# A change to a kernel

A Trainium2 kernel in Tile for eight cores. Each change is traced through the code before it is run; then its result is given, and at the end why.

## The inputs

From the reference program:

~~~python
D_MODEL = 1024
BATCH = 1
SEQ = 512
DEPTH = 1
D_MIX = D_MODEL
N_DN_HEADS = 4
DN_HEAD_DIM = 128
D_DN = N_DN_HEADS * DN_HEAD_DIM
CONV_K = 4
CHUNK = 64
POOL_WINDOWS = (2, 4, 8, 16)
N_POOL_GROUPS = len(POOL_WINDOWS)
D_POOL = D_MIX - D_DN
POOL_GROUP_DIM = D_POOL // N_POOL_GROUPS
D_IN_PROJ = 4 * D_DN + 2 * N_DN_HEADS + D_POOL
SPLITS = (3 * D_DN, 4 * D_DN, 4 * D_DN + N_DN_HEADS, 4 * D_DN + 2 * N_DN_HEADS)
N_EXPERTS = 32
TOP_K = 4
D_EXPERT = D_MODEL
SWIGLU_LIMIT = 7.0
SWIGLU_ALPHA = 1.702
MOE_BLOCK = 256
RMS_EPS = 1e-6
L2_EPS = 1e-6
kernel_name = 'hybrid_deltanet_pool_moe_block'
_drawn_inputs = setup_float32
def setup_float32(seed: int = 0) -> dict:
    key = jax.random.key(0)
    ks = jax.random.split(key, 18)
    L = DEPTH
    f32 = jnp.float32
    def nrm(k, shape, scale):
        return jax.random.normal(k, shape, f32) * scale
    x = nrm(ks[0], (BATCH, SEQ, D_MODEL), 1.0)
    attn_norm_w = 1.0 + nrm(ks[1], (L, D_MODEL), 0.02)
    w_in = nrm(ks[2], (L, D_MODEL, D_IN_PROJ), D_MODEL ** -0.5)
    conv_w = nrm(ks[3], (L, CONV_K, 3 * D_DN), CONV_K ** -0.5)
    a_log = jnp.log(jax.random.uniform(ks[4], (L, N_DN_HEADS), f32, 1.0, 16.0))
    dt = jnp.exp(jax.random.uniform(ks[5], (L, N_DN_HEADS), f32, math.log(1e-3), math.log(1e-1)))
    dt_bias = dt + jnp.log(-jnp.expm1(-dt))
    dn_norm_w = 1.0 + nrm(ks[6], (L, DN_HEAD_DIM), 0.02)
    pool_w = nrm(ks[7], (L, N_POOL_GROUPS, POOL_GROUP_DIM, POOL_GROUP_DIM), POOL_GROUP_DIM ** -0.5)
    pool_scale = 1.0 + nrm(ks[8], (L, D_POOL), 0.1)
    w_out = nrm(ks[9], (L, D_MIX, D_MODEL), D_MIX ** -0.5)
    ffn_norm_w = 1.0 + nrm(ks[10], (L, D_MODEL), 0.02)
    w_router = nrm(ks[11], (L, D_MODEL, N_EXPERTS), D_MODEL ** -0.5)
    b_router = nrm(ks[12], (L, N_EXPERTS), 0.01)
    w_gate_up = nrm(ks[13], (L, N_EXPERTS, D_MODEL, 2 * D_EXPERT), D_MODEL ** -0.5)
    b_gate_up = nrm(ks[14], (L, N_EXPERTS, 2 * D_EXPERT), 0.01)
    w_down = nrm(ks[15], (L, N_EXPERTS, D_EXPERT, D_MODEL), D_EXPERT ** -0.5)
    b_down = nrm(ks[16], (L, N_EXPERTS, D_MODEL), 0.01)
    final_norm_w = 1.0 + nrm(ks[17], (D_MODEL,), 0.02)
    return {'x': x, 'attn_norm_w': attn_norm_w, 'w_in': w_in, 'conv_w': conv_w,
            'a_log': a_log, 'dt_bias': dt_bias, 'dn_norm_w': dn_norm_w,
            'pool_w': pool_w, 'pool_scale': pool_scale, 'w_out': w_out,
            'ffn_norm_w': ffn_norm_w, 'w_router': w_router, 'b_router': b_router,
            'w_gate_up': w_gate_up, 'b_gate_up': b_gate_up, 'w_down': w_down,
            'b_down': b_down, 'final_norm_w': final_norm_w}
def setup_float32(seed=0):
    import zlib
    import numpy as np
    out = dict(_drawn_inputs(seed))
    spreads = {}
    factors = {'b_gate_up': 8.0, 'b_down': 8.0, 'final_norm_w': 2.871}
    for name, (base, spread) in spreads.items():
        noise = np.random.default_rng([zlib.crc32(name.encode()), seed]).standard_normal(out[name].shape)
        drawn = base * np.exp(spread * noise) if base else spread * noise
        out[name] = __import__('jax').numpy.asarray(drawn.astype(out[name].dtype))
    for name, factor in factors.items():
        out[name] = (out[name] * factor).astype(out[name].dtype)
    return out
def setup_inputs():
    return {k: jnp.asarray(v).astype(jnp.bfloat16) for k, v in setup_float32(0).items()}
~~~

## The kernel

This version passes the check below. Parts that the changes do not touch are left out, as marked.

~~~python
import numpy as np
import concourse.bass as bass
from concourse import masks, mybir
F32 = mybir.dt.float32
F16 = mybir.dt.float16
BF = mybir.dt.bfloat16
I32 = mybir.dt.int32
AF = mybir.ActivationFunctionType
ALU = mybir.AluOpType
ALL = ("core_a", "core_b", "hbm")
CAP = 128
NEG = -1.0e30
# ... lines 13 to 39 left out
def kernel(tc, ins, outs):
    nc = tc.nc
    G8 = [list(range(8))]
# ... lines 43 to 47 left out
    es = ExitStack()
    with es:
        es.enter_context(tc.manual_schedule())
        sb = es.enter_context(tc.sbuf_pool(name="sb", bufs=1))
        ps = es.enter_context(tc.psum_pool(name="ps", bufs=8))
        cur = [0]
        total = 196 * 1024
        def at(shape, dt, name, offset):
            return sb.tile(shape, dt, name=name, offset=offset)
        K = 1024
# ... lines 58 to 80 left out
        def psum(shape, dt=F32, name="pt"):
            return ps.tile(shape, dt, name=name, tag="ps")
# ... lines 83 to 86 left out
        ident, tri_lt, bigM, bigQ, iota1, ones16 = (cd[:, i, :] for i in range(6))
# ... lines 88 to 109 left out
        x1 = keep([64, 1024], F32, "x1")
# ... lines 111 to 114 left out
        idb = keep([128, 128], BF, "idb")
# ... lines 116 to 153 left out
        def ld(out, in_, after=None):
# ... lines 155 to 163 left out
        def load_gu(e, part=range(16), after=None):
# ... lines 165 to 170 left out
        dn = [None] * 4
        def load_dn(e, part=range(8), after=None):
            if dn[e] is None:
                dn[e] = at([128, 8, 1024], BF, f"dn{e}", OFF_DN[e % 2])
            for q in part:
                ld(dn[e][:, q, :], dnw[0, e, q * 128:(q + 1) * 128, :], after)
                after = None
        def load_dn3():
            dn[3] = at([128, 8, 1024], BF, "dn3", OFF_DN[1])
            for q in range(4):
                c = slice(q * 256, (q + 1) * 256)
                ld(dn[3][:, :, c], dnw[0, 3, :, c].rearrange("(k p) c -> p k c", p=128))
# ... lines 183 to 217 left out
        def heat(n, width=512):
            pw = psum([128, 512], F32, "heat")
# ... lines 220 to 225 left out
        id32 = keep([64, 64], F32, "id32")
        id16 = dnp([128, 128], F16, "id16")
        nc.vector.tensor_copy(id16[:], idb[:])
        nc.vector.tensor_copy(id32[:], idb[0:64, 0:64])
# ... lines 230 to 236 left out
        pts = [pt2[k // 2][:, k % 2] for k in range(8)]
# ... lines 238 to 249 left out
        def tr(f):
            for k in range(8):
                nc.tensor.transpose(pts[k][:, f, :], xt[:, f, k * 128:(k + 1) * 128], idb[:])
        def hev(k, eng):
            src = pts[k].rearrange("p a b -> p (a b)")
            if eng == "v":
                nc.vector.tensor_scalar(out=hT[:, k, :], in0=src, scalar1=aT[:, k:k + 1], scalar2=None, op0=ALU.mult)
            else:
                nc.scalar.activation(hT[:, k, :], src, AF.Copy, scale=aT[:, k:k + 1])
        def split(dst, src):
            nc.vector.tensor_copy(dst[:, 0, :], src)
            nc.vector.tensor_tensor(out=dst[:, 1, :], in0=src, in1=dst[:, 0, :], op=ALU.subtract)
# ... lines 262 to 267 left out
        nc.tensor.transpose(pa[:], vecA[:], idb[0:8, 0:8])
# ... lines 269 to 272 left out
        nc.scalar.activation(rx[:], ss[:, 0:4], AF.Ln, scale=1.0 / 1024, bias=cb[:, 0:1])
        nc.scalar.activation(rx[:], rx[:], AF.Exp, scale=-0.5)
# ... lines 275 to 287 left out
        def inproj(n, pt, ks):
            for k in ks:
# ... lines 290 to 301 left out
        def silu_act(n, pc, steps=range(3)):
            w = sg32[n]
            if 0 in steps:
                nc.scalar.activation(w[:], pc[:], AF.Exp, scale=-1.0)
            if 1 in steps:
                nc.scalar.activation(w[:], w[:], AF.Ln, bias=cb[:, 1:2])
            if 2 in steps:
                nc.scalar.activation(w[:], w[:], AF.Exp, scale=-1.0)
# ... lines 310 to 318 left out
        def l2_act(n, pq):
            nc.scalar.activation(sg32[n][:], pq[:], AF.Ln, bias=cb[:, 0:1])
            nc.scalar.activation(rt[n][:], sg32[n][:], AF.Exp, scale=-0.5, bias=cb[:, 2:3] if n == "q" else cb[:, 3:4])
# ... lines 322 to 325 left out
        nc.tensor.transpose(pv[:], vec[:], idb[0:12, 0:12])
# ... lines 327 to 333 left out
        nc.scalar.activation(rxrow[:], pRx[:], AF.Copy)
# ... lines 335 to 352 left out
        nc.vector.tensor_copy(ba[:, :, 0:1], bar[:, :, bass.ds(hsel, 1)])
        nc.vector.tensor_scalar(out=sv(4), in0=bar[:, :, bass.ds(hsel + 4, 1)].rearrange("p a b -> p (a b)"),
                                scalar1=scf[:, 1:2], scalar2=None, op0=ALU.add)
# ... lines 356 to 360 left out
        nc.vector.scalar_tensor_tensor(out=sv(4), in0=sv(4), scalar=0.0, in1=sv(3), op0=ALU.max, op1=ALU.add)
# ... lines 362 to 369 left out
        nc.vector.tensor_tensor(out=nlb, in0=nlb, in1=sv(0), op=ALU.add)
# ... lines 371 to 377 left out
        def rowsum(dst, big, cr=range(4)):
            for c in cr:
                if big is not None:
                    nc.tensor.matmul(C(dst, c), lhsT=ident, rhs=big, start=True, stop=False)
                for a in range(2):
                    nc.tensor.matmul(C(dst, c), lhsT=gbc[:, 4 * a + c, :], rhs=tri_le, start=(big is None and a == 0),
# ... lines 384 to 388 left out
        nc.vector.tensor_tensor(out=sv(11), in0=gcum, in1=nlb, op=ALU.subtract)
        nc.vector.tensor_tensor(out=sv(7), in0=gtot, in1=gcum, op=ALU.subtract)
# ... lines 391 to 402 left out
        def decay_rows(i):
            for c in range(2 * i, 2 * i + 2):
                nc.scalar.activation(D[:, c, :], C(pM, c), AF.Exp, scale=-1.0, bias=s4[:, 11, c:c + 1])
# ... lines 406 to 415 left out
        nc.scalar.activation(sv(13), nlb, AF.Exp, scale=-1.0)
# ... lines 417 to 433 left out
        def evac(i, dst, src):
            if i == 0:
                nc.vector.tensor_copy(dst, src)
            else:
                nc.scalar.activation(dst, src, AF.Copy)
        def mm(i, pairs, name, n=128):
            pt = psum([128, 2, n], F32, name)
            for j in range(2):
                for a, (l, r) in enumerate(pairs):
                    nc.tensor.matmul(pt[:, j, :], lhsT=ident if l is None else l[:, j, :],
                                     rhs=ident if r is None else r[:, j, :], start=(a == 0), stop=(a == len(pairs) - 1))
# ... lines 445 to 451 left out
        for i in range(2):
            for j in range(2):
                nc.tensor.transpose(pt8[i][:, j, :], M8[i][:, j, :], ident)
# ... lines 455 to 459 left out
        for i in range(2):
            nc.gpsimd.tensor_tensor(out=IB8[i][:], in0=B8[i][:], in1=bc2(ident), op=ALU.add)
# ... lines 462 to 487 left out
        for c in range(4):
            nc.tensor.transpose(ptk[:, c, :], C(kn, c), ident)
# ... lines 490 to 510 left out
        for c in range(4):
            nc.scalar.activation(kd[:, c, :], ptk[:, c, :], AF.Copy, scale=s4[:, 9, c:c + 1])
# ... lines 513 to 515 left out
        for i, w in enumerate((1, 2, 4, 8)):
            t = dnp([128, 528], F16, f"pw{i}")
# ... lines 518 to 520 left out
            nc.gpsimd.tensor_tensor(out=t[:, 16:528], in0=a[:, 16:528], in1=a[:, 16 - w:528 - w], op=ALU.add)
# ... lines 522 to 543 left out
        first = True
        for i in range(2):
            pt = psum([128, 2, 128], F32, "pw")
            for j in range(2):
                c = 2 * i + j
                nc.tensor.matmul(pU[:, c, :], lhsT=NN[i][:, j, :], rhs=X3[i][:, j, 128:192], start=first, stop=False,
                                 skip_group_check=True)
                first = False
                nc.tensor.matmul(pU[:, c, :], lhsT=ident, rhs=X1[i][:, j, 128:192], start=False, stop=True,
                                 skip_group_check=True)
            for j in range(2):
                nc.tensor.matmul(pt[:, j, :], lhsT=X3[i][:, j, 0:128], rhs=NN[i][:, j, :], start=True, stop=False)
                nc.tensor.matmul(pt[:, j, :], lhsT=X1[i][:, j, 0:128], rhs=ident, start=False, stop=True)
            wT[i] = dnp([128, 2, 128], F16, f"wT{i}")
            nc.scalar.activation(wT[i][:], pt[:], AF.Copy)
        mixT = at([128, 512], F16, "mixT", 128 * K)
        pw2 = psum([128, 9], BF, "pw2")
        nc.tensor.transpose(pw2[:], vecB[:], idb[0:9, 0:9])
# ... lines 562 to 564 left out
        nc.tensor.transpose(pb[:], bgr[:], idb[0:64, 0:64])
        nc.vector.tensor_copy(bgT[:], pb[:])
        nc.gpsimd.tensor_scalar(out=bgT1[:], in0=bgT[:], scalar1=1.0, scalar2=None, op0=ALU.add)
        nc.gpsimd.tensor_tensor(out=wrf[:], in0=wr[:], in1=fT[:].unsqueeze(2).to_broadcast([128, 8, 32]), op=ALU.mult)
        mr = at([128, 8, 64], F16, "mr", 131 * K)
        sr = at([64, 8, 64], F32, "sr", 132 * K)
        es1 = ExitStack()
        cc = es1.enter_context(tc.collective(replica_groups=G8, shared_outs=[mr[:], sr[:]], sems=1))
# ... lines 573 to 575 left out
        ssb = at([64, 512], F32, "ssb", 129 * K)
        S = None
        def tail(c, vn, S):
            oc = slice(c * 128, (c + 1) * 128)
            if c > 0:
                nc.tensor.matmul(pO[:, oc], lhsT=S[:], rhs=C(qe, c), start=False, stop=False, skip_group_check=True)
            nc.tensor.matmul(pO[:, oc], lhsT=vn[:], rhs=C(QK, c), start=(c == 0), stop=True, skip_group_check=True)
            nc.scalar.activation(osq[:, oc], pO[:, oc], AF.Square)
            last = nc.vector.scalar_tensor_tensor(out=mixT[0:64, oc], in0=pO[:, oc], scalar=dT[0:64, 0:1], in1=s2["v"][0:64, oc],
                                           op0=ALU.mult, op1=ALU.mult)
            nc.tensor.matmul(pss[:, oc], lhsT=onesb[0:64, 0:64], rhs=osq[:, oc], start=True, stop=True)
            nc.scalar.activation(ssb[:, oc], pss[:, oc], AF.Copy)
            return last
# ... lines 589 to 595 left out
        for c in range(4):
            i, j = divmod(c, 2)
            if c > 0:
                nc.tensor.matmul(pU[:, c, :], lhsT=wT[i][:, j, :], rhs=S[:], start=False, stop=True, skip_group_check=True)
            vn = dnp([128, 64], F16, f"vn{c}")
            nc.vector.tensor_copy(vn[:], pU[:, c, :])
            Sc = S
            if c < 3:
                pS = psum([128, 64], F32, "pS")
                nc.tensor.matmul(pS[:], lhsT=kd[:, c, :], rhs=vn[:], start=True, stop=True)
                S = dnp([128, 64], F16, f"S{c}")
                if c == 0:
                    nc.vector.tensor_copy(S[:], pS[:])
                else:
                    nc.vector.scalar_tensor_tensor(out=S[:], in0=Sc[:], scalar=gt[:, c:c + 1], in1=pS[:],
                                                   op0=ALU.mult, op1=ALU.add)
            if c == 0:
                pool_mm(2)
            last = tail(c, vn, Sc)
            if c == 0:
                pool_mm(3)
                nc.scalar.activation(mixT[64:128, :], pY[64:128, :], AF.Copy, scale=dT[64:128, 0:1])
        heat(6)
        load_dn(0)
        load_wo()
        load_gu(1, range(10))
        load_gu(1, range(10, 16), after=last)
        tl = Alloc((134 * K, 140 * K), (128 * K, 131 * K))
        with es1:
            n = cc.remote_dma_broadcast_einops(mr[:], mixT[:].rearrange("p (s f) -> p s f", s=8),
                                               remote_sem=cc.sems[0], rearrange="R P S F -> S P R F")
            n += cc.remote_dma_broadcast_einops(sr[:], ssb[:].rearrange("p (s f) -> p s f", s=8),
                                                remote_sem=cc.sems[0], rearrange="R P S F -> S P R F")
            cc.wait_inc(cc.sems[0], n, acquire=[mr[:], sr[:]])
        pw = psum([64, 512], F32, "heat")
        nc.tensor.matmul(pw[:], lhsT=id32[:], rhs=sr[:].rearrange("p s f -> p (s f)"), start=True, stop=True)
# ... lines 632 to 634 left out
        nc.vector.tensor_tensor(out=sh[:], in0=sr5[:, :, 0, :], in1=sr5[:, :, 1, :], op=ALU.add)
        nc.scalar.activation(sh[:], sh[:], AF.Ln, scale=1.0 / 128, bias=cb[0:64, 0:1])
        nc.scalar.activation(shh[:], sh[:], AF.Exp, scale=-0.5)
# ... lines 638 to 640 left out
        hall_ = mo([128, 2, 4, 512], BF, "hall")
        hall = [hall_[:, hf] for hf in range(2)]
        gall = mo([128, 4, 40], F16, "gall")
        AGP = "R (f p) d -> S (R p) f d"
        es2 = ExitStack()
        cc = es2.enter_context(tc.collective(replica_groups=G8, shared_outs=[hall_[:], gall[:]], sems=3))
        H = lambda t, hf: t[:, hf * 512:(hf + 1) * 512]
# ... lines 648 to 652 left out
        for hf in range(2):
            po = psum([64, 512])
            for R in range(8):
                nc.tensor.matmul(po[:], lhsT=mr[:, R, :], rhs=H(wo[:, R], hf), start=(R == 0), stop=(R == 7))
            nc.vector.tensor_tensor(out=H(x1, hf), in0=po[:], in1=H(xr, hf), op=ALU.add)
            if hf == 0:
                half_done = nc.vector.tensor_tensor(out=x1b[0][:], in0=H(x1, 0), in1=H(fwr, 0), op=ALU.mult)
                nc.scalar.activation(H(junk, 0), H(x1, 0), AF.Square, accum_out=st[:, 0:1])
        pl = psum([64, 32])
        px = [psum([128, 4, 64], F32, f"px{hf}") for hf in range(2)]
        for hf in range(2):
            for k in range(4):
                kk = hf * 4 + k
                nc.tensor.transpose(px[hf][:, k, :], x1[:, kk * 128:(kk + 1) * 128], id32[:])
        nc.scalar.activation(x1T[0][:], px[0][:], AF.Copy)
        nc.vector.tensor_copy(x1T[1][:], px[1][:])
        nc.scalar.activation(H(junk, 1), H(x1, 1), AF.Square, accum_out=st[:, 5:6])
        nc.vector.tensor_tensor(out=st[:, 0:1], in0=st[:, 0:1], in1=st[:, 5:6], op=ALU.add)
        nc.scalar.activation(st[:, 1:2], st[:, 0:1], AF.Ln, scale=1.0 / 1024, bias=cb[0:64, 0:1])
        nc.scalar.activation(st[:, 1:2], st[:, 1:2], AF.Exp, scale=-0.5)
        for k in range(8):
            nc.tensor.matmul(pl[:], lhsT=x1T[k // 4][:, k % 4, :], rhs=wrf[:, k, :], start=(k == 0), stop=(k == 7))
        rows_done = nc.vector.tensor_tensor(out=x1b[1][:], in0=H(x1, 1), in1=H(fwr, 1), op=ALU.mult)
# ... lines 676 to 679 left out
        nc.vector.scalar_tensor_tensor(out=Lx[:, 0:32], in0=pl[:], scalar=st[:, 1:2], in1=br[:], op0=ALU.mult, op1=ALU.add)
# ... lines 681 to 697 left out
        load_dn(1, range(4))
        load_dn(1, range(4, 6), after=half_done)
        load_dn(1, range(6, 7), after=rows_done)
        load_dn(1, range(7, 8), after=gates_done)
# ... lines 702 to 704 left out
        with es2:
            nh = [cc.remote_dma_broadcast_einops(hall[hf], x1b[hf][:], remote_sem=cc.sems[hf], repeat=AGP,
                                                 sizes={"f": 4, "p": 16}) for hf in range(2)]
            ng = cc.remote_dma_broadcast_einops(gall[:], gs16[:], remote_sem=cc.sems[2], repeat=AGP, sizes={"f": 4, "p": 16})
            cc.wait_inc(cc.sems[0], nh[0], acquire=[hall[0]])
            cc.wait_inc(cc.sems[1], nh[1], acquire=[hall[1]])
            cc.wait_inc(cc.sems[2], ng, acquire=[gall[:]])
# ... lines 712 to 715 left out
        nc.vector.tensor_scalar(out=msk, in0=gall[:, :, bass.ds(pid_v * 4, 4)], scalar1=0.0, scalar2=None, op0=ALU.is_gt)
# ... lines 717 to 727 left out
        cmax = mo([1, 1], I32, "cmax")
        nc.vector.tensor_scalar(out=cnt[:], in0=pc[0:1, :], scalar1=1.0, scalar2=float(CAP), op0=ALU.max, op1=ALU.min)
        nc.vector.tensor_reduce(out=cmax[:], in_=pc[0:1, :], axis=mybir.AxisListType.X, op=ALU.max)
        posm = mo([128, 4, 4], F32, "posm")
        nc.vector.scalar_tensor_tensor(out=posm[:], in0=pp_[:], scalar=1.0, in1=msk, op0=ALU.add, op1=ALU.mult)
        ET = mybir.EngineType
        P = [mo([128, 4, CAP], BF, f"P{e}") for e in range(4)]
        def build_p(e):
            for f in range(4):
                nc.vector.tensor_scalar(out=P[e][:, f, :], in0=iota1[:, 0:CAP], scalar1=posm[:, f, e:e + 1],
                                        scalar2=rs[:, f:f + 1], op0=ALU.is_equal, op1=ALU.mult)
        build_p(0)
        build_p(1)
        PE, VE, AE = nc.tensor, nc.vector, nc.scalar
        def load_count(e):
            v = nc.values_load(cnt[0:1, e:e + 1], engines=(ET.PE, ET.DVE, ET.Activation), min_val=1, max_val=CAP,
                               skip_runtime_bounds_check_because="clamped by the instruction that writes it")
            PE.move_shape([PE.shape_register(e)], [[(1, v)]])
            for eng in (VE, AE):
                eng.move_shape([eng.shape_register(e), eng.shape_register(4 + e)], [[(1, v)], [(1, v), (CAP, 4)]])
        cols = lambda ap, eng, e: ap.shape_from_register(eng.shape_register(e))
        cols4 = lambda ap, eng, e: ap.shape_from_register(eng.shape_register(4 + e))
        XT = [mo([128, 8, CAP], BF, f"XT{e}") for e in range(4)]
        XT_off = mo.p - 8 * K
        def dispatch(e):
            for h in range(2):
                pt = psum([128, 4, CAP], F32, "pd")
                for k in range(4):
                    for f in range(4):
                        nc.tensor.matmul(cols(pt[:, k, :], PE, e), lhsT=hall[h][:, f, k * 128:(k + 1) * 128],
                                         rhs=cols(P[e][:, f, :], PE, e), start=(f == 0), stop=(f == 3))
                if h == 0:
                    nc.scalar.activation(cols4(XT[e][:, 0:4, :], AE, e), cols4(pt[:], AE, e), AF.Copy)
                else:
                    nc.vector.tensor_copy(cols4(XT[e][:, 4:8, :], VE, e), cols4(pt[:], VE, e))
        gl2 = mo([128, 4, 4, 2], F16, "gl2")
        nc.gpsimd.memset(gl2[:], 1.0)
        gsl = mo([CAP, 4], F32, "gsl")
        Wc = mo([CAP, 4, 512], F16, "Wc")
        def slot_gates():
            pgs = psum([CAP, 4, 2])
            for e in range(4):
                for f in range(4):
                    nc.tensor.matmul(pgs[:, e, :], lhsT=P[e][:, f, :], rhs=gl2[:, f, e, :], start=(f == 0), stop=(f == 3))
            nc.vector.tensor_scalar(out=gsl[:], in0=pgs[:, :, 1], scalar1=1.0e-30, scalar2=None, op0=ALU.max)
            nc.vector.reciprocal(gsl[:], gsl[:])
            nc.vector.tensor_tensor(out=gsl[:], in0=gsl[:], in1=pgs[:, :, 0], op=ALU.mult)
        def slot_tokens(e):
            pw = psum([CAP, 512], BF)
            for f in range(4):
                nc.tensor.transpose(pw[:, f * 128:(f + 1) * 128], P[e][:, f, :], idb[:])
            nc.vector.tensor_scalar(out=Wc[:, e, :], in0=pw[:], scalar1=0.0, scalar2=None, op0=ALU.is_gt)
        y = at([CAP, 4, 1024], F16, "y", 24 * K)
        act = [mo([128, 8, CAP], BF, f"act{i}") for i in range(2)]
        gt_ = mo([128, 8, CAP], F16, "gate")
        ut_ = mo([128, 8, CAP], F16, "up")
        nc.gpsimd.memset(gt_[:], 0.0)
        nc.gpsimd.memset(ut_[:], 0.0)
        def gate_up(e, between=None):
            a = act[e % 2]
            q4 = lambda t, hf: t[:, hf * 4:hf * 4 + 4, :]
            for part, dst in ((0, gt_), (1, ut_)):
                for hf in range(2):
                    pt = psum([128, 4, CAP], F32, "pgu")
                    for t in range(4):
                        ft = part * 8 + hf * 4 + t
                        for k in range(8):
                            nc.tensor.matmul(cols(pt[:, t, :], PE, e), lhsT=gu[e][:, k, ft * 128:(ft + 1) * 128],
                                             rhs=cols(XT[e][:, k, :], PE, e), start=(k == 0), stop=(k == 7))
                    for t in range(4):
                        b = e * 16 + part * 8 + hf * 4 + t
                        if part == 0:
                            nc.vector.tensor_scalar(out=cols(dst[:, hf * 4 + t, :], VE, e), in0=cols(pt[:, t, :], VE, e),
                                                    scalar1=bgT[:, b:b + 1], scalar2=7.0, op0=ALU.add, op1=ALU.min)
                        else:
                            nc.scalar.activation(cols(dst[:, hf * 4 + t, :], AE, e), cols(pt[:, t, :], AE, e), AF.Identity,
                                                 bias=bgT1[:, b:b + 1])
                    if part == 0 and hf == 0 and between is not None:
                        between()
                    if part == 0:
                        nc.scalar.activation(q4(a, hf), q4(gt_, hf), AF.Sigmoid, scale=1.702)
                    if part == 0 and hf == 1:
                        for h in range(2):
                            nc.vector.tensor_tensor(out=q4(gt_, h), in0=q4(gt_, h), in1=q4(a, h), op=ALU.mult)
                    if part == 1:
                        nc.vector.tensor_scalar(out=cols4(q4(ut_, hf), VE, e), in0=cols4(q4(ut_, hf), VE, e), scalar1=-6.0, scalar2=8.0,
# ... lines 814 to 831 stand in the diff
                for t in range(4):
                    nc.tensor.transpose(pw[:, t, :], yT[e % 2][h][:, t, :], ident)
                src = pw[:].rearrange("p a b -> p (a b)")
                if h == 0:
                    nc.scalar.activation(H(y[:, e], h), src, AF.Copy, scale=gsl[:, e:e + 1])
                else:
                    nc.vector.tensor_scalar(out=H(y[:, e], h), in0=src, scalar1=gsl[:, e:e + 1], scalar2=None, op0=ALU.mult)
        load_count(0)
        dispatch(0)
        load_count(1)
        build_p(2)
        build_p(3)
        nc.vector.tensor_copy(gl2[:, :, :, 0], gall[:, :, bass.ds(pid_v * 4, 4)])
        dispatch(1)
        load_count(2)
        load_count(3)
        gate_up(0)
        dispatch(2)
        dispatch(3)
        for i in range(2):
# ... lines 852 to 866 stand in the diff
            A = Alloc((48 * K, 64 * K))
            pe = A([128, 4], F32, "pe")
            ge = A([128, 4, 2], F16, "ge")
            be = A([128, 16], F32, "be")
            ber = A([128, 1], F32, "ber")
            gx = A([CAP, 1], F32, "gx")
            Px = A([128, 4, CAP], BF, "Px")
            XTx = A([128, 8, CAP], BF, "XTx")
            hx = A([128, 16, CAP], F16, "hx")
            gx_, ux_ = hx[:, 0:8, :], hx[:, 8:16, :]
            ax = A([128, 8, CAP], BF, "ax")
            yx = A([CAP, 1024], F16, "yx")
            Wx = A([CAP, 512], F16, "Wx")
            passes = -(-512 // CAP) - 1
            posx = A([128, 4, 4 * passes], F32, "posx")
            flat = lambda ap: ap.rearrange("p o c -> p (o c)")
            for i in range(passes):
                nc.vector.tensor_scalar(out=posx[:, :, 4 * i:4 * i + 4], in0=posm[:], scalar1=-float((i + 1) * CAP), scalar2=None,
                                        op0=ALU.add)
            with tc.For_i(0, 4 * passes, hint_engines=()) as i:
                e = i % 4
                one = bass.ds(e, 1)
                for q in range(8):
                    r = slice(q * 128, (q + 1) * 128)
                    nc.gpsimd.dma_start(out=gux[:, q, :], in_=guw[0, one, r, :].rearrange("o p c -> p (o c)"))
                    nc.gpsimd.dma_start(out=dnx[:, q, :], in_=dnw[0, one, r, :].rearrange("o p c -> p (o c)"))
                nc.vector.tensor_copy(pe[:], posx[:, :, bass.ds(i, 1)].rearrange("p f o -> p (f o)"))
                nc.vector.tensor_copy(ge[:], gl2[:, :, one, :].rearrange("p f o t -> p (f o) t"))
                nc.vector.tensor_copy(be[:, 0:8], bgT[:, bass.ds(e * 16, 8)])
                nc.vector.tensor_copy(be[:, 8:16], bgT1[:, bass.ds(e * 16 + 8, 8)])
                for f in range(4):
                    nc.vector.tensor_scalar(out=Px[:, f, :], in0=iota1[:, 0:CAP], scalar1=pe[:, f:f + 1],
                                            scalar2=rs[:, f:f + 1], op0=ALU.is_equal, op1=ALU.mult)
                with tc.For_i(0, 8, hint_engines=()) as k:
                    pt = psum([128, CAP], F32, "px")
                    for f in range(4):
                        nc.tensor.matmul(pt[:], lhsT=hall_[:, bass.ds(k // 4, 1), f, bass.ds((k % 4) * 128, 128)]
                                         .rearrange("p o c -> p (o c)"), rhs=Px[:, f, :], start=(f == 0), stop=(f == 3))
                    nc.vector.tensor_copy(flat(XTx[:, bass.ds(k, 1), :]), pt[:])
                pgs = psum([CAP, 2], F32, "px")
                pw = psum([CAP, 512], BF, "px")
                for f in range(4):
                    nc.tensor.matmul(pgs[:], lhsT=Px[:, f, :], rhs=ge[:, f, :], start=(f == 0), stop=(f == 3))
                    nc.tensor.transpose(pw[:, f * 128:(f + 1) * 128], Px[:, f, :], idb[:])
                nc.vector.tensor_scalar(out=gx[:], in0=pgs[:, 1:2], scalar1=1.0e-30, scalar2=None, op0=ALU.max)
                nc.vector.reciprocal(gx[:], gx[:])
                nc.vector.tensor_tensor(out=gx[:], in0=gx[:], in1=pgs[:, 0:1], op=ALU.mult)
                nc.vector.tensor_scalar(out=Wx[:], in0=pw[:], scalar1=0.0, scalar2=None, op0=ALU.is_gt)
                with tc.For_i(0, 16, hint_engines=()) as t:
                    pt = psum([128, CAP], F32, "px")
                    for k in range(8):
                        nc.tensor.matmul(pt[:], lhsT=gux[:, k, bass.ds(t * 128, 128)], rhs=XTx[:, k, :],
                                         start=(k == 0), stop=(k == 7))
                    nc.vector.tensor_copy(ber[:], be[:, bass.ds(t, 1)])
                    nc.vector.tensor_scalar(out=flat(hx[:, bass.ds(t, 1), :]), in0=pt[:], scalar1=ber[:, 0:1],
                                            scalar2=None, op0=ALU.add)
                nc.vector.tensor_scalar(out=gx_, in0=gx_, scalar1=7.0, scalar2=None, op0=ALU.min)
                nc.scalar.activation(ax[:], gx_, AF.Sigmoid, scale=1.702)
                nc.vector.tensor_tensor(out=gx_, in0=gx_, in1=ax[:], op=ALU.mult)
                nc.vector.tensor_scalar(out=ux_, in0=ux_, scalar1=-6.0, scalar2=8.0, op0=ALU.max, op1=ALU.min)
                nc.vector.tensor_tensor(out=ax[:], in0=gx_, in1=ux_, op=ALU.mult)
                for hf in range(2):
                    pt = psum([CAP, 512], F32, "px")
                    for k in range(8):
                        nc.tensor.matmul(pt[:], lhsT=ax[:, k, :], rhs=H(dnx[:, k], hf), start=(k == 0), stop=(k == 7))
                    nc.scalar.activation(H(yx, hf), pt[:], AF.Copy, scale=gx[:, 0:1])
                for f in range(4):
                    for hf in range(2):
# ... lines 935 to 972 stand in the diff
                dt = h * 4 + t
                for k in range(8):
                    nc.tensor.matmul(cols(pt[:, t, :], PE, 3), lhsT=dn[3][:, k, dt * 128:(dt + 1) * 128],
                                     rhs=cols(act[1][:, k, :], PE, 3), start=(k == 0), stop=(k == 7))
            if h == 0:
# ... lines 978 to 990 stand in the diff
        fw = fin([128, 512], BF, "fw")
        for hf in range(2):
            nc.sync.dma_start(out=fw[64 * hf:64 * hf + 64, :],
                              in_=ins["final_norm_w"][hf * 512:(hf + 1) * 512].unsqueeze(0).to_broadcast([64, 512]))
        pairs = fin([128, 128], F32, "pairs")
        for a in range(2):
            for b in range(2):
                nc.gpsimd.tensor_copy(pairs[64 * a:64 * a + 64, 64 * b:64 * b + 64], cd[64 * a:64 * a + 64, 0, 64 * a:64 * a + 64])
# ... lines 999 to 1021 stand in the diff
                cc.wait_inc(cc.sems[i], ns[i], acquire=[rc[i // 2][i % 2][:]])
        pf = [psum([128, 512], F32, f"pf{hf}") for hf in range(2)]
# ... lines 1024 to 1032 stand in the diff
        jk = fin([128, 512], F16, "jk")
        sq2 = fin([128, 2], F32, "sq2")
        yo = [fin([128, 256], BF, f"yo{c}") for c in range(2)]
        yall = [at([128, 8, 256], BF, f"yall{c}", 32 * K + 4 * K * c) for c in range(2)]
        for hf in range(2):
            r = slice(64 * hf, 64 * hf + 64)
            nc.scalar.activation(jk[r], half(hf), AF.Square, accum_out=sq2[r, 0:1])
            nc.vector.tensor_tensor(out=xf[r], in0=half(hf), in1=fw[r], op=ALU.mult)
        pn = psum([128, 1], F32, "pn")
        nc.tensor.matmul(pn[:], lhsT=pairs[:], rhs=sq2[:, 0:1], start=True, stop=True)
        nc.scalar.activation(sq2[:, 1:2], pn[:], AF.Ln, scale=1.0 / 1024, bias=cb[:, 0:1])
# ... lines 1044 to 1054 stand in the diff
                (nc.sync if hf == 0 else nc.scalar).dma_start(
                    out=outs[0][0][:, o:o + 256].rearrange("(r p) f -> p r f", r=8), in_=yall[c][64 * hf:64 * hf + 64])
~~~

## The check

Each version is built for the chip and then run in the instruction-level simulator with its race detector on. The run must end, and the outputs must be finite and agree with the reference within bounds. A version can fail by a data race, a semaphore race, a deadlock, NaN or inf, wrong values, a read of memory that it has not written, or a refusal by the build. The simulator fills memory that was never written with NaN and refuses most reads of bytes that still belong to an earlier tile. Tile gives a tile its slot at its first write; tiles of one tag take their slots in the order in which the code first writes them, while other ready work may be reordered; a deadlock over slots is found when the kernel is built.

## Change 1, to the kernel above

~~~diff
--- before.py
+++ after.py
@@ -814,18 +814,20 @@
                                                 op0=ALU.max, op1=ALU.min)
                         nc.vector.tensor_tensor(out=q4(a, hf), in0=q4(gt_, hf), in1=q4(ut_, hf), op=ALU.mult)
         yT = [[at([128, 4, CAP], F16, f"yT{i}{h}", XT_off + i * 2 * K + h * K) for h in range(2)] for i in range(2)]
-        def down(e):
-            pts = [psum([128, 4, CAP], F32, "pdn") for h in range(2)]
-            for ks in (range(4), range(4, 8)):
-                for h in range(2):
-                    for t in range(4):
-                        dt = h * 4 + t
-                        for k in ks:
-                            nc.tensor.matmul(cols(pts[h][:, t, :], PE, e), lhsT=dn[e][:, k, dt * 128:(dt + 1) * 128],
-                                             rhs=cols(act[e % 2][:, k, :], PE, e), start=(k == 0 and t == 0), stop=(k == 7),
-                                             skip_group_check=True)
-            nc.scalar.activation(cols4(yT[e % 2][0][:], AE, e), cols4(pts[0][:], AE, e), AF.Copy)
-            nc.vector.tensor_copy(cols4(yT[e % 2][1][:], VE, e), cols4(pts[1][:], VE, e))
+        def down(e, part=None):
+            for h in range(2):
+                pt = psum([128, 4, CAP], F32, "pdn")
+                for t in range(4):
+                    dt = h * 4 + t
+                    for k in range(8):
+                        nc.tensor.matmul(cols(pt[:, t, :], PE, e), lhsT=dn[e][:, k, dt * 128:(dt + 1) * 128],
+                                         rhs=cols(act[e % 2][:, k, :], PE, e), start=(k == 0), stop=(k == 7))
+                if part is not None and h == 0:
+                    part()
+                if h == 0:
+                    nc.scalar.activation(cols4(yT[e % 2][0][:], AE, e), cols4(pt[:], AE, e), AF.Copy)
+                else:
+                    nc.vector.tensor_copy(cols4(yT[e % 2][1][:], VE, e), cols4(pt[:], VE, e))
         def turn(e, hs=range(2)):
             for h in hs:
                 pw = psum([CAP, 4, 128], F16, "pyt")
@@ -852,15 +854,11 @@
             for h in range(2):
                 nc.gpsimd.memset(yT[i][h][:], 0.0)
         slot_gates()
-        gate_up(1)
-        for e in range(4):
-            slot_tokens(e)
-        down(0)
-        load_dn(2)
-        gate_up(2, lambda: turn(0))
-        down(1)
-        load_dn3()
-        turn(1)
+        snd, rc = ([[at([128, 2, 512], F16, f"{n}{hf}{fp}", o + 2 * K * (2 * hf + fp)) for fp in range(2)] for hf in range(2)]
+                   for n, o in (("snd", 0), ("rc", 8 * K)))
+        acc_ = at([128, 4, 1024], F16, "acc", 16 * K)
+        acc = [acc_[:, f, :] for f in range(4)]
+        nc.gpsimd.memset(acc_[:], 0.0)
         def overflow():
             gux = at([128, 8, 2048], BF, "gux", 64 * K)
             dnx = at([128, 8, 1024], BF, "dnx", 32 * K)
@@ -935,38 +933,40 @@
                         pt = psum([128, 512], F32, "px")
                         nc.tensor.matmul(pt[:], lhsT=Wx[:, f * 128:(f + 1) * 128], rhs=H(yx, hf), start=True, stop=True)
                         nc.vector.tensor_tensor(out=H(acc[f], hf), in0=pt[:], in1=H(acc[f], hf), op=ALU.add)
-        snd, rc = ([[at([128, 2, 512], F16, f"{n}{hf}{fp}", o + 2 * K * (2 * hf + fp)) for fp in range(2)] for hf in range(2)]
-                   for n, o in (("snd", 0), ("rc", 8 * K)))
-        acc_ = at([128, 4, 1024], F16, "acc", 16 * K)
-        acc = [acc_[:, f, :] for f in range(4)]
-        def combine01():
-            for f in range(4):
-                for hf in range(2):
-                    pt = psum([128, 512], F32, "pcb")
-                    for e in range(2):
-                        nc.tensor.matmul(pt[:], lhsT=Wc[:, e, f * 128:(f + 1) * 128], rhs=H(y[:, e], hf),
-                                         start=(e == 0), stop=(e == 1))
-                    if hf == 1:
-                        nc.scalar.activation(H(acc[f], hf), pt[:], AF.Copy)
+        def check_overflow():
+            many = nc.values_load(cmax[0:1, 0:1], min_val=0, max_val=512,
+                                  skip_runtime_bounds_check_because="a count of tokens")
+            with tc.If(many > CAP, preferred_fallthrough_block=False):
+                overflow()
+        gate_up(1)
+        for e in range(4):
+            slot_tokens(e)
+        down(0)
+        load_dn(2)
+        gate_up(2, lambda: turn(0))
+        down(1, check_overflow)
+        load_dn3()
+        gate_up(3, lambda: turn(1))
+        down(2)
+        held = [[None] * 4 for _ in range(2)]
+        by_pe = ((3,), (1, 3))
+        def combine(es, hf, fs=range(4)):
+            for f in fs:
+                first, last, pe = es[0] == 0, es[-1] == 3, f in by_pe[hf]
+                if first:
+                    held[hf][f] = psum([128, 512], F32, "pcb")
+                pt = held[hf][f]
+                if first and pe:
+                    nc.tensor.matmul(pt[:], lhsT=ident, rhs=H(acc[f], hf), start=True, stop=False, skip_group_check=True)
+                for e in es:
+                    nc.tensor.matmul(pt[:], lhsT=Wc[:, e, f * 128:(f + 1) * 128], rhs=H(y[:, e], hf),
+                                     start=(e == 0 and not pe), stop=(e == 3), skip_group_check=True)
+                if last:
+                    d = snd[hf][f // 2][:, f % 2, :]
+                    if pe:
+                        nc.scalar.activation(d, pt[:], AF.Copy)
                     else:
-                        nc.vector.tensor_copy(H(acc[f], hf), pt[:])
-        held = [[None] * 4 for _ in range(2)]
-        def combine2(hf):
-            for f in range(4):
-                pt = held[hf][f] = psum([128, 512], F32, "pcb")
-                if f % 2 == 1:
-                    nc.tensor.matmul(pt[:], lhsT=ident, rhs=H(acc[f], hf), start=True, stop=False, skip_group_check=True)
-                nc.tensor.matmul(pt[:], lhsT=Wc[:, 2, f * 128:(f + 1) * 128], rhs=H(y[:, 2], hf),
-                                 start=(f % 2 == 0), stop=False, skip_group_check=True)
-        def combine3(hf):
-            for f in range(4):
-                pt, d = held[hf][f], snd[hf][f // 2][:, f % 2, :]
-                nc.tensor.matmul(pt[:], lhsT=Wc[:, 3, f * 128:(f + 1) * 128], rhs=H(y[:, 3], hf), start=False, stop=True,
-                                 skip_group_check=True)
-                if f % 2 == 0:
-                    nc.vector.tensor_tensor(out=d, in0=pt[:], in1=H(acc[f], hf), op=ALU.add)
-                else:
-                    nc.scalar.activation(d, pt[:], AF.Copy)
+                        nc.vector.tensor_tensor(out=d, in0=pt[:], in1=H(acc[f], hf), op=ALU.add)
         def down3(h):
             pt = psum([128, 4, CAP], F32, "pdn")
             for t in range(4):
@@ -978,13 +978,6 @@
                 nc.scalar.activation(cols4(yT[1][0][:], AE, 3), cols4(pt[:], AE, 3), AF.Copy)
             else:
                 nc.vector.tensor_copy(cols4(yT[1][1][:], VE, 3), cols4(pt[:], VE, 3))
-        combine01()
-        gate_up(3)
-        down(2)
-        many = nc.values_load(cmax[0:1, 0:1], min_val=0, max_val=512,
-                              skip_runtime_bounds_check_because="a count of tokens")
-        with tc.If(many > CAP, preferred_fallthrough_block=False):
-            overflow()
         fin = Alloc((40 * K, 64 * K))
         bd = fin([32, 1024], BF, "bd")
         nc.sync.dma_start(out=bd[:], in_=ins["b_down"][0])
@@ -999,23 +992,28 @@
         pgt = psum([32, 64])
         nc.tensor.transpose(pgt[:], gat[:], id32[:])
         gT = fin([32, 64], F16, "gT")
+        x1s = fin([64, 2, 1024], BF, "x1s")
+        nc.gpsimd.tensor_copy(x1s[:, 0, :], x1[:])
+        nc.gpsimd.tensor_tensor(out=x1s[:, 1, :], in0=x1[:], in1=x1s[:, 0, :], op=ALU.subtract)
         nc.vector.tensor_copy(gT[:], pgt[:])
         es3 = ExitStack()
         cc = es3.enter_context(tc.collective(replica_groups=G8, shared_outs=[r[:] for h in rc for r in h], sems=4))
+        combine([0, 1], 0)
         turn(2)
         with es3:
             def send(hf):
                 return [cc.remote_dma_broadcast_einops(rc[hf][fp][:], snd[hf][fp][:], remote_sem=cc.sems[2 * hf + fp],
                                                        rearrange="R (S p) f d -> S (R p) f d") for fp in range(2)]
             down3(0)
-            combine2(0)
+            combine([2], 0)
             turn(3, [0])
+            combine([0, 1, 2], 1, [0, 1])
             down3(1)
-            combine3(0)
+            combine([3], 0)
             ns = send(0)
             turn(3, [1])
-            combine2(1)
-            combine3(1)
+            combine([0, 1, 2], 1, [2, 3])
+            combine([3], 1)
             ns += send(1)
             nc.scalar.preload_act_table_set(ACTSET)
             for i in range(4):
@@ -1024,9 +1022,8 @@
         half = lambda hf: pf[hf][64 * hf:64 * hf + 64, :]
         for hf in range(2):
             nc.tensor.matmul(half(hf), lhsT=gT[:], rhs=H(bd, hf), start=True, stop=False)
-        for hf in range(2):
-            nc.tensor.matmul(half(hf), lhsT=id32[:], rhs=H(x1, hf), start=False, stop=False)
-        for hf in range(2):
+            for i in range(2):
+                nc.tensor.matmul(half(hf), lhsT=idb[0:64, 0:64], rhs=x1s[:, i, hf * 512:hf * 512 + 512], start=False, stop=False)
             for f in range(4):
                 nc.tensor.matmul(half(hf), lhsT=bsum[:, f, :], rhs=rc[hf][f // 2][:, f % 2, :], start=False, stop=(f == 3))
         xf = fin([128, 512], F32, "xf")
@@ -1044,11 +1041,13 @@
         nc.scalar.activation(sq2[:, 1:2], sq2[:, 1:2], AF.Exp, scale=-0.5)
         nc.vector.tensor_scalar(out=yo[0][:], in0=xf[:, 0:256], scalar1=sq2[:, 1:2], scalar2=None, op0=ALU.mult)
         nc.scalar.activation(yo[1][:], xf[:, 256:512], AF.Copy, scale=sq2[:, 1:2])
-        with tc.collective(replica_groups=G8, shared_outs=[yall[0][:], yall[1][:]], sems=2) as cc:
-            ns = [cc.remote_dma_broadcast_einops(yall[c][:], yo[c][:], remote_sem=cc.sems[c], repeat="R p f -> S p R f")
-                  for c in range(2)]
+        with tc.collective(replica_groups=G8, shared_outs=[yall[0][:], yall[1][:]], sems=4) as cc:
+            ns = [cc.remote_dma_broadcast_einops(yall[c][64 * hf:64 * hf + 64], yo[c][64 * hf:64 * hf + 64],
+                                                 remote_sem=cc.sems[2 * c + hf], repeat="R p f -> S p R f")
+                  for c in range(2) for hf in range(2)]
             for c in range(2):
-                cc.wait_inc(cc.sems[c], ns[c], acquire=[yall[c][:]])
+                for hf in range(2):
+                    cc.wait_inc(cc.sems[2 * c + hf], ns[2 * c + hf], acquire=[yall[c][64 * hf:64 * hf + 64]])
         for c in range(2):
             for hf in range(2):
                 o = hf * 512 + c * 256
~~~

### Trace

1. The hunks in order.
 - `down(e, part=None)`: one PSUM tile "pdn" per half instead of two tiles with split k ranges. `start` is now set per t. `part()` runs between half 0's matmuls and its evacuation.
 - `snd`, `rc` (0 to 16K) and `acc_` (16K to 24K) are declared earlier, and `acc_` is memset to 0 on GpSimd.
 - The value load and `tc.If` move into `check_overflow`, called from `down(1, ...)`. `turn(1)` moves into `gate_up(3)`. `combine01/2/3` become one `combine` holding PSUM tiles in `held`.
 - `x1s` [64,2,1024] BF is new in `fin`. Combines are interleaved with `down3` and `turn`.
 - The final sum takes `x1` through `idb` and `x1s` instead of `id32` and `x1`.
 - The last collective has 4 semaphores, one per (c, half).

2. `down` accumulation. For e=0, h=0, t=0, k runs 0..7 with start at 0 and stop at 7; then t=1 starts in the same bank. Does t=1's start destroy t=0's sum? The Trainium skill's PSUM page says `first_mm` clears bits over the bank and quadrants, not data, and t=0 is already complete. At t=3, only t=3's own columns are added to. The evacuation reads the first v columns of each of four blocks of 128, exactly those written. Half 1 has its own tile. Closed.

3. `act` and `yT` reuse. `down(0)` reads `act[0]` before `gate_up(2)` writes it; `down(1)` reads `act[1]` before `gate_up(3)` writes it. `down(2)` writes `yT[0]` after `turn(0)` in `gate_up(2)`. `turn(1)` in `gate_up(3)` reads `yT[1]` before `down3` writes it. `dn[3]` is loaded by `load_dn3()` after `down(1)`, the last reader of that buffer. Each pair is in a true order that Tile records as a dependency. Closed.

4. The If in the middle of `down(1)`. The half 0 "pdn" tile is held across `overflow()`, whose body writes more than eight tiles of tag "ps" (pgs, pw, loop tiles, two down tiles, eight scatter tiles). Does a slot cycle back onto the held tile, whose release stands after the If? A strict ring of eight would give a deadlock. The passing code decides: `pU` is first written before pw, pw, pw2 and pb; then pS (c=0), `pO` and `pss` follow, first written inside the c loop. With `pY`, first written after pb, that is nine tiles with `pU`, and pS for c=1 is a tenth, yet `pU` is still read at c=3. So a freed slot can be taken past a held one. Inside the If one slot is held and seven remain, and each overflow tile is read within its own body. No cycle.

5. Memory under overflow. `gux` takes 64K to 96K, `dnx` 32K to 48K and `A` 48K to 64K. Previously this ran after `gate_up(3)`; now `gu[3]` must survive it. Every load into the `gu` and `dn` buffers after `gate_up(0)` is printed: only `load_dn(2)` and `load_dn3()`. The four `gu` buffers, 32 KiB each, likely coexist at `gate_up(0)` and are disjoint. `y` and the old `acc` (16K to 32K) were written before `gate_up(3)` in passing code, so `gu[3]` is not there either. Which buffer lies at 64K is set in left-out lines. Placement by index would put `gu[1]` at 32K, `gu[2]` at 64K and `gu[3]` at 96K, both of the former finished after `gate_up(2)`. No printed line contradicts this, and none proves it. It remains an uncertainty, not a finding.

6. `dn[1]` half 1 is read after the If. `dn[3]`, in the same `OFF_DN[1]` buffer, was live across the old If and read by `down3` afterwards, so overflow's ranges do not cover it. `hall_`, `posm`, `gl2`, `rs` and `bgT` are written before the new place. Python names `acc`, `H` and `overflow` exist when `check_overflow` is called. Closed.

7. Early `acc_`. Is zero the right initial value? Overflow adds with `in1=H(acc[f], hf)`, and `combine` adds `acc` once: for f in `by_pe` through `ident` with start=True, otherwise in the vector add at the end. The expert terms come from PSUM alone. The sum equals the old one. The memset's bytes follow `gate_up(0)`; neighbouring `y` at 24K does not overlap 16K to 24K. `snd` and `rc` are only declared early, and slots follow first writes. Closed.

8. `combine` by hand. hf=0, es=[0,1]: f=0 starts at e=0, adds e=1; f=3 starts with `ident`, then e=0 has start=False. [2] adds without start; [3] adds with stop and evacuates. hf=1, es=[0,1,2]: f=0 starts at e=0; f=1 starts with `ident`; fs=[2,3] follow later, f=3 by `ident`. Then [3] closes all four. Every tile gets one start and four expert terms. Each fills a bank of 2 KiB, so no start clears another group's bits.
 Inputs: y[0] and y[1] come from `turn(0)`, `turn(1)`; y[2] from `turn(2)` before `combine([2],0)`; y[3] half 0 from `turn(3,[0])` before `combine([3],0)`, half 1 from `turn(3,[1])` before `combine([3],1)`.

9. PSUM count. Four tiles are held from `combine([0,1],0)`. `turn(2)` takes two briefly, `down3(0)` one, `turn(3,[0])` one. Then two more are held, six in all, and `down3(1)` makes seven. `combine([3],0)` frees four before `turn(3,[1])` and the last two tiles. A strict ring would stop at the fifth held tile, but step 4 excludes a ring. At no point do eight held tiles wait on a later PE instruction; short tiles are evacuated by ACT or DVE code that precedes. Closed.

10. `send(0)` follows `combine([3],0)`, which writes all four f rows of `snd[0]`; `send(1)` follows `combine([3],1)`. Semaphore numbers 2*hf+fp and the four waits keep their pairing. `rc` stays inside the same collective entry. Closed.

11. `x1s`: row 0 is bf16(x1), row 1 the residue rounded to bf16, both by GpSimd from SBUF, which is legal. The matmuls use K=64 with `idb[0:64, 0:64]`, two bf16 operands, N=512, output 64 partitions at 64*hf. The two parts recover x1 to about 16 bits. For each hf: start with `gT`, two adds, then four `rc` adds with stop at f=3. The banks `pf[0]`, `pf[1]` are distinct. `fin` grows by 4096 bytes; the printed tiles (2048+4096+128+1024+512+2048+1024+8+1024 = 11912) leave ample room in 24 KiB.

12. Final collective. The index 2*c+hf of `sems` and `ns` matches the list order: c outer, hf inner. Each half of `yall[c]` is [64,8,256], its source [64,256]; both halves of `yo` are written by the 128-partition scaling. The output DMA reads `yall[c][64 * hf:64 * hf + 64]`, each acquired by its wait. Different semaphores serve different transfers, as the Trainium skill's DMA page advises for transfers in flight. Closed.

13. Weighing. No fault follows from the printed lines. The riskiest new access is overflow's `gux` at 64K before `gate_up(3)`; the printed loads show `gu[3]` as its own buffer, though its offset is unseen. Second is the held "pdn" tile across the If, closed by the life of `pU`. The forecast is that the run ends with matching values.

Verdict before the run: it passes the check (chance of passing: 79 in 100).

### Result

The version deadlocked.

~~~text
concourse.bass_interp.DeadlockException: Deadlock detected!
Tile px_2071 (needed by I-2015, BassTileConditionalBlock from kernel.py::939) is waiting for a slot of tag 'ps' of pool 'ps' (bufs=8); only 1 of that tag's slots is held (by pdn_1975), but this control-flow block can't start until as many are free as its body uses.
If the tiles on a line above must be live at the same time, raise bufs= for their tag or give some of them another tag.
Core 0, ins I-2158, InstActivation from kernel.py::828 deadlocked waiting for instruction I-2015, BassTileConditionalBlock from kernel.py::939 to start in instruction I-2158
Core 0, ins I-2160, InstMatmult from kernel.py::823 deadlocked waiting for instruction I-2156, InstMatmult from kernel.py::934 to start in instruction I-2160
Core 0, ins I-2160, InstMatmult from kernel.py::823 deadlocked waiting for instruction I-2015, BassTileConditionalBlock from kernel.py::939 to start in instruction I-2160
Core 0, ins I-2161, InstMatmult from kernel.py::823 deadlocked waiting for instruction I-2156, InstMatmult from kernel.py::934 to start in instruction I-2161
Core 0, ins I-2161, InstMatmult from kernel.py::823 deadlocked waiting for instruction I-2160, InstMatmult from kernel.py::823 to start in instruction I-2161
Core 0, ins I-2162, InstMatmult from kernel.py::823 deadlocked waiting for instruction I-2161, InstMatmult from kernel.py::823 to start in instruction I-2162
Core 0, ins I-2164, InstMatmult from kernel.py::823 deadlocked waiting for instruction I-2163, Inst
~~~

## Trying a fix

The message says the block from line 939, the `tc.If` in `check_overflow`, needs a slot for px_2071 while pdn_1975 holds one of eight. Such a block starts only when as many slots are free as its body uses; since one holder stops it, `overflow()` counts for all eight. Step 4 left it seven. In `down(1, check_overflow)`, `part()` stands after half 0's matmuls but before the `nc.scalar.activation` that evacuates them. That activation, I-2158 from line 828, waits for I-2015, the block, and the block waits for its release: a cycle. The change's placement of `part()` set it off. The message is cut. A repair can end the tile's life before the block. Calling `part()` after half 0's evacuation does this and keeps the check inside `down(1)`; half 1's tile is not yet written. `gate_up` already evacuates before `between()`.

~~~diff
--- before.py
+++ after.py
@@ -823,8 +823,8 @@
                         nc.tensor.matmul(cols(pt[:, t, :], PE, e), lhsT=dn[e][:, k, dt * 128:(dt + 1) * 128],
                                          rhs=cols(act[e % 2][:, k, :], PE, e), start=(k == 0), stop=(k == 7))
-                if part is not None and h == 0:
-                    part()
                 if h == 0:
                     nc.scalar.activation(cols4(yT[e % 2][0][:], AE, e), cols4(pt[:], AE, e), AF.Copy)
+                    if part is not None:
+                        part()
                 else:
                     nc.vector.tensor_copy(cols4(yT[e % 2][1][:], VE, e), cols4(pt[:], VE, e))
~~~

With half 0 evacuated first, the last reader of pdn_1975 precedes the block, and no other PSUM tile is live there, so eight slots can be free. Later, `combine` and `down3` together hold at most seven. The patch adds no tile or byte. The remaining risk is what the deadlock hid: `gux` and `dnx` now come before `gate_up(3)` and `down(2)`, and the offsets of `gu[3]` and `dn[2]` stand in left-out lines. They are likely clear of 32K to 96K. Chance of passing: 82 in 100.

The patched version passed the check.

The run confirms that evacuating half 0 before `part()` cures the deadlock; the patched version was not run on a chip. The check stays inside `down(1)`, before half 1, but half 0's evacuation can no longer come after the block. Calling `check_overflow()` before `down(1)` is another place, untested. The forecast's "likely clear of 32K to 96K" guessed at left-out lines, and the pass does not prove those offsets.

## Why change 1 failed

The deciding rule is in the message itself: a control-flow block starts only when as many slots of the tag are free as its body uses. `overflow()` writes 14 tiles of tag "ps", counting the body of each `tc.For_i` once, so it can ask for all of `bufs=8`. Before the change, the If stood after `down(2)` had evacuated both halves, and no tile of that tag was held across it.

On a chip. The build stops while the instructions are being ordered, so no program exists and nothing reaches a chip.

The trace in hindsight. Step 4 went wrong. It raised the right question, counted the body's tiles as more than eight, and closed with "Inside the If one slot is held and seven remain, and each overflow tile is read within its own body. No cycle." It assumed that a block's slots are handed out one at a time, as in straight code. The life of `pU` rules out a strict ring, but says nothing of a block's entry condition.

Step 13 repeated the error by ranking the held tile as closed by the life of `pU`. Step 9's count of at most seven fits the passing run. Step 5's doubt about `gux` is not what failed, and the patched version still has the overflow check before `gate_up(3)` and passes.

To carry over. When an If or loop is moved to a point where a tile of its pool tag is still held and its body uses none of the held ones, count the slots its whole body uses, which is never more than `bufs` however many tiles it writes, against `bufs` less those held, because the block must have them all free before it starts. Check also whether the held tile's release stands after the block.
